# A change to a kernel

A Trainium2 kernel in Tile. Each change is traced through the code before it is run; then its result is given, and at the end why.

## The inputs

From the reference program:

~~~python
D_MODEL = 1024
BATCH = 1
SEQ = 256
DEPTH = 2
GRID_W = 64
CTX_LEN = 256
HEAD_DIM = 64
N_Q_HEADS = 8
N_KV_HEADS = 2
Q_PER_KV = N_Q_HEADS // N_KV_HEADS
ATTN_WIDTH = N_Q_HEADS * HEAD_DIM
KV_WIDTH = N_KV_HEADS * HEAD_DIM
N_FOURIER_GROUPS = 8
FOURIER_GROUP_DIM = 64
FOURIER_WIDTH = N_FOURIER_GROUPS * FOURIER_GROUP_DIM
MIX_WIDTH = ATTN_WIDTH + FOURIER_WIDTH
IN_WIDTH = ATTN_WIDTH + 2 * KV_WIDTH + FOURIER_WIDTH
WINDOW = 128
BLOCK = 128
FFN_HIDDEN = -(-8 * D_MODEL // (3 * 256)) * 256
ROPE_THETA = 10000.0
ROPE_PAIRS_PER_AXIS = HEAD_DIM // 4
RMS_EPS = 1e-6
N_MOD = 6
NEG_INF = -1e30
CHUNK = 64
D_RWKV = D_MODEL // 2
RWKV_HEAD = 64
RWKV_HEADS = D_RWKV // RWKV_HEAD
LORA_W = 64
LORA_A = 64
LORA_V = 32
LORA_G = 160
RWKV_GN_EPS = 64e-5
D_MLSTM = D_MODEL // 2
MLSTM_HEADS = 4
MLSTM_HEAD = D_MLSTM // MLSTM_HEADS
CONV_W = 4
MLSTM_NORM_EPS = 1e-5
D_FF = ((8 * D_MODEL // 3 + 255) // 256) * 256
NORM_EPS = 1e-6
HALF = 0.5
N_GATE = 2 * D_MODEL
def setup_inputs(seed=0):
    out = dict(first_inputs(seed))
    for name, value in second_inputs(seed + 1).items():
        if name != "x":
            out[name + "_2"] = value
    return out
def setup_inputs(seed=0):
    import zlib
    import numpy as np
    out = dict(_drawn_inputs(seed))
    spreads = {}
    factors = {'sink': 8.0,
     'rw_w_up_2': 4.106,
     'rw_a0_2': 3.311,
     'rw_k_k_2': 4.796,
     'rw_k_a_2': 2.863,
     'rw_gn_w_2': 3.502,
     'rw_gn_b_2': 7.171,
     'vres_bias_2': 62.32,
     'ml_conv_b_2': 8.0,
     'ml_i_bias_2': 64.0,
     'ml_norm_w_2': 3.248,
     'vres_down_2': 8.0,
     'vres_up_2': 8.0,
     'ffn2_norm_2': 3.263}
    for name, (base, spread) in spreads.items():
        noise = np.random.default_rng([zlib.crc32(name.encode()), seed]).standard_normal(out[name].shape)
        drawn = base * np.exp(spread * noise) if base else spread * noise
        out[name] = __import__('jax').numpy.asarray(drawn.astype(out[name].dtype))
    for name, factor in factors.items():
        out[name] = (out[name] * factor).astype(out[name].dtype)
    return out
~~~

## The kernel

This version passes the check below. Parts that the changes do not touch are left out, as marked.

~~~python
import math
from collections import deque
from contextlib import ExitStack
import numpy as np
import concourse.bass as bass
import concourse.tile as tile
from concourse import mybir
from concourse._compat import with_exitstack
from concourse.masks import make_identity
F32 = mybir.dt.float32
F32R = mybir.dt.float32r
AF = mybir.ActivationFunctionType
ALU = mybir.AluOpType
AX = mybir.AxisListType
P = 128
D = 1024
KT = D // P
S = 256
NH = 8
HD = 64
DFF = 2816
NB = DFF // P
CW = 2048
EPS = 1e-6
N_IN = 5928
N4 = 17
HELD = 6
FFN_PARTS = ((0, 8), (8, 8), (16, 6))
class Weights:
# ... lines 30 to 35 stand in the diff
        self.phase = 0
    def define(self, key, src, by):
        rows, cols = src.shape
        self.defs[key] = (src.rearrange("(k p) c -> p k c", p=P), rows // P, cols, by)
    def piece(self, key, j):
        _, kt, cols, by = self.defs[key]
        if by == "c":
            h = min(cols, CW // 2 // kt)
            return slice(0, kt), slice(j * h, min(cols, j * h + h))
        h = CW // 2 // cols
        return slice(j * h, min(kt, j * h + h)), slice(0, cols)
    def begin(self):
        if self.recording:
            return
        for n, (key, j, ph) in enumerate(self.order):
            if key not in self.first:
                self.first[key] = len(self.chunks)
                self.chunks.append(key)
# ... lines 54 to 64 stand in the diff
        return [z[:, : kt * cols].rearrange("p (k c) -> p k c", k=kt) for z in t]
    def _split(self):
        nc = self.nc
        key, j, ph = self.order[self.n_split]
        while self.n_raw < min(len(self.chunks), self.first[key] + 1 + self.raw_ahead):
            self._load()
        ks, cs = self.piece(key, j)
        src = self.raws[key][:, ks, cs]
        pool = self.more if self.more is not None and ph == self.phase and self.n_split % 2 else self.hl_pool
        hi, lo = self._tiles(pool, src.shape[1], src.shape[2])
        nc.scalar.copy(hi, src)
        nc.vector.tensor_tensor(lo, src, hi.bitcast(F32), op=ALU.subtract)
        self.his[self.n_split] = (hi, lo)
        self.n_split += 1
    def pump(self):
# ... lines 80 to 90 left out
class Fill:
    def __init__(self):
        self.gens = deque()
    def add(self, *gens):
        self.gens.extend(gens)
    def step(self, n=1):
        while n and self.gens:
            try:
                next(self.gens[0])
                n -= 1
            except StopIteration:
                self.gens.popleft()
    def drain(self):
        self.step(10**9)
class Net:
    def __init__(self, ctx, tc, I, order):
        self.tc, self.nc, self.I = tc, tc.nc, I
        nc = self.nc
        self.pp = ctx.enter_context(tc.tile_pool(name="pp", bufs=1))
        self.raw = ctx.enter_context(tc.tile_pool(name="raw", bufs=2))
        self.hl = ctx.enter_context(tc.tile_pool(name="hl", bufs=4))
        self.sm = ctx.enter_context(tc.tile_pool(name="sm", bufs=2))
        self.ps = ctx.enter_context(tc.tile_pool(name="ps", bufs=8, space=bass.MemoryType.PSUM))
        self.W = Weights(nc, self.raw, self.hl, order)
        self.fill = Fill()
        self.ident = self.pp.tile([P, P], F32, name="ident")
        make_identity(nc, self.ident)
# ... lines 118 to 123 stand in the diff
        t = pool.tile(shape, F32, name=name, tag=name)
        self.nc.gpsimd.dma_start(t, src)
        return t
    def mm3(self, out, a, b, start, stop):
        mm = self.nc.tensor.matmul
        mm(out, lhsT=a[0], rhs=b[0], start=start, stop=False)
        mm(out, lhsT=a[0], rhs=b[1], start=False, stop=False)
        mm(out, lhsT=a[1], rhs=b[0], start=False, stop=stop)
    def fm(self, w, hT, n, out, part=None):
        kt = w[0].shape[1]
        for k in part or range(kt):
            self.mm3(out, (w[0][:, k, :], w[1][:, k, :]), (hT[0][:, k, :n], hT[1][:, k, :n]), k == 0, k == kt - 1)
    def tm(self, out, hT, t, w, kk, k, kt):
        ts = slice(t * P, (t + 1) * P)
        self.mm3(out, (hT[0][:, k, ts], hT[1][:, k, ts]), (w[0][:, kk, :], w[1][:, kk, :]), k == 0, k == kt - 1)
    def split(self, hi, lo, src):
        self.nc.scalar.copy(hi, src)
        self.nc.vector.tensor_tensor(lo, src, hi.bitcast(F32), op=ALU.subtract)
    def small(self, tag, n=1):
        return self.sm.tile([P, n], F32, tag=tag, name=tag, bufs=4)
    def rstd(self, x):
# ... lines 145 to 148 left out
        nc.vector.tensor_scalar(ms, ss, 1.0 / D, EPS, op0=ALU.mult, op1=ALU.add)
# ... lines 150 to 154 left out
    def bc_row(self, pool, name, src, n=D, **kw):
        t = pool.tile([P, n], F32, name=name, tag=name, **kw)
        self.nc.gpsimd.dma_start(t, src.partition_broadcast(P))
        return t
    def define_ffn(self, key, wg, wu, wd, n):
        W = self.W
        for b in range(0, NB, 2):
            by = "k" if b == 0 and n == S else "c"
            for nm, w in (("g", wg), ("u", wu)):
                W.define((key, nm, b), w[:, b * P:(b + 2) * P], by)
        if n > S:
            for b0, nb in FFN_PARTS:
                for c in range(0, D, 512):
                    for k in range(b0, b0 + nb, 4):
                        m = min(4, b0 + nb - k)
                        W.define((key, "d", c, k), wd[k * P:(k + m) * P, c:c + 512], "k")
        else:
            for k in range(0, NB, 2):
                W.define((key, "d", k), wd[k * P:(k + 2) * P, :], "k")
    def ffn_big(self, pool, key, hT, done):
        nc, n = self.nc, 512
        width = FFN_PARTS[0][1]
        for pi, (b0, nb) in enumerate(FFN_PARTS):
            ah = pool.tile([P, width, n], F32R, tag="ah", name="ah")
# ... lines 179 to 184 stand in the diff
                ws = {}
                tail = last and c
                for j in range(nb):
                    if j % 2 == 0:
                        ws[j // 2] = self.W.get((key, "d", c, b0 + j // 4 * 4), j % 4 // 2)
                    if not tail:
                        for t in range(4):
                            self.tm(acc[t], (ah, al), t, ws[j // 2], j % 2, j, nb)
                for t in range(4):
                    if tail:
                        for j in range(nb):
                            self.tm(acc[t], (ah, al), t, ws[j // 2], j % 2, j, nb)
                    done(t, c, acc[t], pi == 0, last)
    def hidden(self, pool, key, hT, n, b, ah, al):
        nc = self.nc
        gs = []
        for j in range(2):
            pg = self.bank("pg")
            self.fm(self.W.get((key, "g", b), j), hT, n, pg[:, :n])
            sg = pool.tile([P, n], F32, tag="sg", name="sg", bufs=4)
            nc.scalar.activation(sg, pg[:, :n], AF.Silu)
            gs.append(sg)
        for j in range(2):
            pu = self.bank("pu")
            self.fm(self.W.get((key, "u", b), j), hT, n, pu[:, :n])
# ... lines 210 to 212 left out
    def ffn_small(self, pool, key, hT, ready, done):
        nc, W, n = self.nc, self.W, S
        W.phase += 1
        W.more = pool
        W.split_ahead = 5
# ... lines 218 to 228 left out
        for t in range(2):
            ready(t)
            pg = self.bank("pg")
            wg = wg or [W.get((key, "g", 0), j) for j in range(2)]
            for k in range(KT):
                self.tm(pg[:, :S], hT, t, wg[k // 4], k % 4, k, KT)
            sg = pool.tile([P, n], F32, tag="sg", name="sg", bufs=4)
            nc.scalar.activation(sg, pg[:, :S], AF.Silu)
            pu = self.bank("pu")
            wu = wu or [W.get((key, "u", 0), j) for j in range(2)]
# ... lines 239 to 248 left out
        hold = []
        for j in range(NB):
            hold.append((j, W.get((key, "d", j // 2 * 2), j % 2)))
            if NB - HELD <= j < NB - 1:
                continue
            for t in range(2):
                for jj, w in hold:
                    for c in (0, 512):
                        cs = slice(c, c + 512)
                        self.tm(acc[t, c], (ah, al), t, (w[0][:, :, cs], w[1][:, :, cs]), 0, jj, NB)
                if j == NB - 1:
                    for c in (0, 512):
                        done(t, c, acc[t, c])
            hold = []
# ... lines 263 to 269 stand in the diff
        nc.scalar.dma_start(cc, I["cc"])
        self.xc = [fp.tile([P, D], F32, name=f"xc{t}") for t in range(2)]
        selb = fp.tile([5, 2, P], F32, name="selb0")
# ... lines 273 to 281 stand in the diff
        self.split(self.cs[:, :, 0:2], self.cs[:, :, 2:4], s)
        self.selb = fp.tile([5, 2, P], F32R, name="selb")
        nc.vector.tensor_copy(self.selb, selb)
# ... lines 285 to 290 stand in the diff
        nc.gpsimd.dma_start(self.nsink, I["sink"].partition_broadcast(P))
# ... lines 292 to 298 stand in the diff
            for q in range(2):
                W.define(("ada", i, j, q), I["w_ada"][i, q * 512:(q + 1) * 512, j * 512:(j + 1) * 512], "k")
        w = I["w_in"][i]
        for c in range(0, 1280, 256):
            W.define(("in", i, c), w[:, c:c + 256], "k" if c < 768 else "c")
        for c in (0, 512):
# ... lines 305 to 314 stand in the diff
            self.modc[i] = self.fp.tile([P, 4, KT, 2], F32, tag=f"modc{i}", name="modc")
        rest = None
        for j in blocks:
            ps = self.bank("ada")
            for q in range(4):
                w = self.W.get(("ada", i, j, q // 2), q % 2)
                for k in range(2):
                    kk = 2 * q + k
                    mm(ps[:4, :], lhsT=self.cs[:, kk, :], rhs=w[0][:, k, :], start=kk == 0, stop=False)
                    mm(ps[:4, :], lhsT=self.cs[:, kk, :], rhs=w[1][:, k, :], start=False, stop=kk == 7)
                if q == 2 and rest:
                    self.ada_rest(i, *rest)
                yield
            rf = self.fp.tile([5, 512], F32, tag="rf", name="rf")
            nc.gpsimd.dma_start(rf[4:5, :], self.I["b_ada"][i:i + 1, j * 512:(j + 1) * 512])
            nc.scalar.copy(rf[:4, :], ps[:4, :])
            rh = self.fp.tile([5, 512], F32R, tag="rh", name="rh")
            rl = self.fp.tile([5, 512], F32R, tag="rl", name="rl")
            self.split(rh, rl, rf)
            rest = (j, rh, rl)
        self.ada_rest(i, *rest)
    def ada_rest(self, i, j, rh, rl):
        nc, mm = self.nc, self.nc.tensor.matmul
        vec, half = divmod(j, 2)
        if vec in (2, 5):
            for s in range(2):
                if (vec, s) not in self.G[i]:
# ... lines 342 to 345 left out
                gs = self.G[i][(vec, s)][:, half * 512:(half + 1) * 512]
# ... lines 347 to 353 left out
        w = {0: 0, 1: 1, 3: 2, 4: 3}[vec]
        dst = self.modc[i][:, w, half * 4:half * 4 + 4, :]
        src = pc[:, :8].rearrange("p (k s) -> p k s", s=2)
        if vec in (0, 3):
            nc.vector.tensor_copy(dst, src)
        else:
            gcol = self.gcols[:, i, 0 if vec == 1 else 1, half * 4:half * 4 + 4]
            nc.vector.scalar_tensor_tensor(dst, src, 1.0, gcol.unsqueeze(2).to_broadcast([P, 4, 2]), op0=ALU.add, op1=ALU.mult)
# ... lines 362 to 364 left out
        return xn
    def modulated(self, i, which, xn, s, hT, c0):
        nc = self.nc
        m = self.modc[i]
        for h in range(2):
            pt = self.bank("pt")
            for k in range(4):
                kk = 4 * h + k
                self.transpose(pt[:, k * P:(k + 1) * P], xn[:, kk * P:(kk + 1) * P])
            y = self.fp.tile([P, 4, P], F32, tag="y", name="y")
            sc = m[:, 2 * which + 1, 4 * h:4 * h + 4, s:s + 1].to_broadcast([P, 4, P])
            sh = m[:, 2 * which, 4 * h:4 * h + 4, s:s + 1].to_broadcast([P, 4, P])
            nc.vector.tensor_tensor(y, pt.rearrange("p (k t) -> p k t", k=4), sc, op=ALU.mult)
            nc.vector.tensor_tensor(y, y, sh, op=ALU.add)
# ... lines 379 to 385 stand in the diff
        for m in range(2):
            ps = self.bank("pf")
            nc.tensor.matmul(ps[:, :S], lhsT=self.dftg[:, m, :], rhs=w.rearrange("p a d -> p (a d)"), start=True, stop=True)
            v = ps[:, :S].rearrange("p (a d) -> p a d", d=HD)
            nc.scalar.copy(ab[0:64, :, m, 0:64], v[0:64])
            nc.scalar.copy(ab[64:128, :, m, 64:128], v[64:128])
        return ab
    def qkv(self, pm, i, hT, nqt, vt, k2, qs):
        nc = self.nc
        for c in (0, 256, 512):
            w = [self.W.get(("in", i, c), j) for j in range(2)]
            for t in range(4 if c == 512 else nqt):
                ps = self.bank("qkv")
                for k in range(KT):
                    self.tm(ps[:, :256], hT, t, w[k // 4], k % 4, k, KT)
                nh = 4 if c < 512 else 2
                nq = nh * HD
                if c == 512:
                    nc.scalar.copy(vt[:, t, :], ps[:, P:256])
                dup = pm.tile([P, 4, 2, HD], F32, tag="pe", name="dup", bufs=4)
                pv = ps[:, :nq].rearrange("p (h d) -> p h d", d=HD)
                if t >= 2:
# ... lines 408 to 415 stand in the diff
                        cv = rc[:, :nh, r::2].unsqueeze(2).to_broadcast([P, nh, 2, HD // 2])
                        sv = rs[:, :nh, 1 - r::2].unsqueeze(2).to_broadcast([P, nh, 2, HD // 2])
                        nc.vector.tensor_tensor(dup[:, :nh, :, r::2], cv, sv, op=ALU.add)
                pt = self.bank("qkT")
                for h in range(nh):
                    self.transpose(pt[:, h * P:(h + 1) * P], dup[:, h].rearrange("p a d -> p (a d)"))
                v = pt[:, :nh * P].rearrange("p (h t) -> p h t", h=nh)
                cols = slice(t * P, (t + 1) * P)
                if c == 512:
                    self.split(k2[0][:, :, cols], k2[1][:, :, cols], v)
                else:
                    dst = qs[:, c // HD:c // HD + 4, cols]
                    nc.scalar.copy(dst, v)
                    nc.vector.tensor_tensor(dst[64:128], v[64:128], dst[64:128].bitcast(F32), op=ALU.subtract)
    def fourier(self, pm, i, hT, nu, fab, out):
        nc, mm = self.nc, self.nc.tensor.matmul
        uT = pm.tile([P, 4, 512], F32, tag="uT", name="uT")
        g = 2 if nu == 512 else 4
        for c in (768, 1024):
            for j in range(2):
                b = (c - 768) // P + j
                ps = self.bank("pu")
                w = self.W.get(("in", i, c), j)
                for k in range(0, KT, g):
                    self.fm(w, hT, nu, ps[:, :nu], range(k, k + g))
                    yield
                nc.scalar.copy(uT[:, b, :nu], ps[:, :nu])
        mixT = out()
        for s in range(nu // S):
            uab = pm.tile([P, 2, 4, 256], F32, tag="uab", name="uab")
            for t in range(2):
                for b2 in range(2):
                    ps = self.bank("uab")
                    for b in range(2):
                        bb = 2 * b2 + b
                        mm(ps[:, b * 256:(b + 1) * 256], lhsT=uT[:, bb, (2 * s + t) * P:(2 * s + t + 1) * P], rhs=fab[:, bb].rearrange("p m d -> p (m d)"), start=True, stop=True)
                    nc.scalar.copy(uab[:, t, 2 * b2:2 * b2 + 2, :].rearrange("p b c -> p (b c)"), ps)
                    yield
            for b in range(4):
                ps = self.bank("four")
                for t in range(2):
                    for m in range(2):
                        mm(ps[:, :S], lhsT=uab[:, t, b, m * P:(m + 1) * P], rhs=self.dft[:, t, m, :], start=t + m == 0, stop=t + m == 2)
                    yield
                self.split(mixT[0][:, 4 + b, s * S:(s + 1) * S], mixT[1][:, 4 + b, s * S:(s + 1) * S], ps[:, :S])
    def attention(self, pm, i, nqt, vt, k2, qs, place, steps):
# ... lines 462 to 464 left out
        def scores(n):
# ... lines 466 to 473 left out
            nm = self.sm.tile([P, 4], F32, tag="nm", name="nm", bufs=6)
            nc.vector.tensor_reduce(nm[:, 0:1], ps[:, :nk], axis=AX.X, op=ALU.max)
            ns = self.nsink[:, i, h:h + 1]
            nc.vector.tensor_scalar(nm[:, 1:2], nm[:, 0:1], -0.125, ns, op0=ALU.mult, op1=ALU.min)
            pe = pm.tile([P, 512], F32, tag="pe", name="pe", bufs=4)
            nc.scalar.activation(pe[:, :nk], ps[:, :nk], AF.Exp, bias=nm[:, 1:2], scale=0.125, accum_out=nm[:, 2:3])
            nc.scalar.activation(nm[:, 3:4], ns, AF.Exp, bias=nm[:, 1:2], scale=-1.0)
            if h == 0:
                live["rden", t] = self.sm.tile([P, NH], F32, tag="rden", name="rden", bufs=3)
            nc.vector.tensor_tensor(live["rden", t][:, h:h + 1], nm[:, 2:3], nm[:, 3:4], op=ALU.add)
            live[n] = pe
        def turn(n):
# ... lines 486 to 491 left out
            pts = pm.tile([P, 512], F32, tag="pts", name="pts", bufs=2)
            nc.scalar.copy(pts[:, :nk], pt[:, :nk])
            live["T", n] = pts
        def values(n):
            t, h = units[n]
            nk, k0 = (512, 0) if t < 2 else (256, 256)
            pts = live.pop(("T", n))
# ... lines 499 to 501 left out
            for j in range(nk // P):
                mm(pv[:, h * HD:(h + 1) * HD], lhsT=pts[:, j * P:(j + 1) * P], rhs=vt[:, k0 // P + j, h // 4 * HD:(h // 4 + 1) * HD], start=j == 0, stop=j == nk // P - 1)
            if h == NH - 1:
                rden = live.pop(("rden", t))
                nc.vector.reciprocal(rden, rden)
                at = pm.tile([P, 512], F32, tag="at", name="at", bufs=2)
                nc.vector.tensor_tensor(at.rearrange("p (h d) -> p h d", d=HD), pv.rearrange("p (h d) -> p h d", d=HD), rden.unsqueeze(2).to_broadcast([P, NH, HD]), op=ALU.mult)
                late.append((t, at))
        def finish():
            while late and place:
                t, at = late.pop(0)
                ps = self.bank("aT")
                for b in range(4):
                    self.transpose(ps[:, b * P:(b + 1) * P], at[:, b * P:(b + 1) * P])
# ... lines 516 to 518 left out
        for n in range(N + 3):
# ... lines 520 to 526 left out
            self.fill.step(steps)
        self.fill.drain()
        finish()
    def post_part(self, i, vec, t, c, ps, m, ss):
# ... lines 531 to 533 left out
        g = self.G[i][(vec, t // 2)][:, c:c + 512]
        nc.vector.tensor_tensor(m[:, c:c + 512], ps, g, op=ALU.mult)
    def post_end(self, m, ss, x):
        nc = self.nc
        ms, r = self.small("ms"), self.small("rstd")
        nc.vector.tensor_scalar(ms, ss[:, 0:1], 1.0 / D, EPS, op0=ALU.mult, op1=ALU.add)
        nc.vector.scalar_tensor_tensor(ms, ss[:, 1:2], 1.0 / D, ms, op0=ALU.mult, op1=ALU.add)
        nc.gpsimd.tensor_tensor(r, ms, self.mhalf[:, 0:1], op=ALU.pow)
        nc.vector.scalar_tensor_tensor(x, m, r, x, op0=ALU.mult, op1=ALU.add)
    def first_layer(self, i):
        nc, tc, I = self.nc, self.tc, self.I
        both = i == 0
        xs = self.x + self.xc
        nqt = 4 if both else 2
        n = nqt * P
        f = {}
# ... lines 550 to 558 stand in the diff
                xn[t] = self.normed(xs[t])
                if t:
                    self.modulated(i, 0, xn[t - 1], (t - 1) // 2, hT, (t - 1) * P)
            fab = self.four_weights(pm, i)
            self.modulated(i, 0, xn[3], 1, hT, 3 * P)
            vt = pm.tile([P, 4, P], F32, tag="v", name="v")
            k2 = [pm.tile([P, 2, 512], F32R, tag=f"k2{a}", name=f"k2{a}") for a in range(2)]
            qs = pm.tile([P, NH, 512], F32R, tag="qs", name="qs")
            self.qkv(pm, i, hT, nqt, vt, k2, qs)
            place = []
# ... lines 569 to 579 stand in the diff
                acc = [self.bank("wo") for _ in range(nqt)]
                w = []
                for k2_ in range(4):
                    w.append(self.W.get(("out", i, c, k2_ // 2 * 4), k2_ % 2))
                    if c == 0:
# ... lines 585 to 590 stand in the diff
                            self.tm(acc[t], mixT, t, w[k // 2], k % 2, k, KT)
                    self.post_part(i, 2, t, c, acc[t], mt[:, t, :], ss[t])
                    if c:
                        self.post_end(mt[:, t, :], ss[t], xs[t])
        with ExitStack() as ctx:
            pf = ctx.enter_context(tc.tile_pool(name=f"ffn{i}", bufs=1))
            hT = [pf.tile([P, KT, n], F32R, tag=f"hT{a}", name=f"hT{a}") for a in range(2)]
            f = pf.tile([P, nqt, D], F32, tag="f", name="f")
            ss = {t: self.small("ss2", 2) for t in range(nqt)}
            if both:
                xn = {}
                for t in range(4):
# ... lines 603 to 610 stand in the diff
                    if first:
                        nc.scalar.copy(dst, ps)
                    else:
                        nc.vector.tensor_tensor(dst, ps, dst, op=ALU.add)
                    if last:
                        self.post_part(i, 5, t, c, dst, f[:, t, :], ss[t])
                        if c:
                            self.post_end(f[:, t, :], ss[t], xs[t])
                self.ffn_big(pf, ("ffn", i), hT, done)
                self.fill.drain()
            else:
                xn = [self.normed(xs[t]) for t in range(2)]
                def ready(t):
                    self.modulated(i, 1, xn[t], 0, hT, t * P)
                def done(t, c, ps):
# ... lines 626 to 629 left out
    def setup_second(self, sp):
        nc, I = self.nc, self.I
        self.sp = sp
        const = lambda name, shape: self.const(sp, name, shape, I[name])
        self.c2 = const("c2", [P, 2, NC2])
        mu = self.c2[:, :, C2["mu"]:C2["mu"] + 15]
        self.om = sp.tile([P, 2, 15], F32, name="om")
        nc.vector.tensor_scalar(self.om, mu, -1.0, 1.0, op0=ALU.mult, op1=ALU.add)
        self.hsel = const("hsel", [P, 4, 8])
        self.hbc = const("hbc", [8, 4, P])
        self.cen = const("cen", [P, P])
        self.blk = const("blk", [P, P])
        self.gtm = const("gtm", [P, 2, HD])
        self.lvl = const("lvl", [P, 6, P])
        self.tri = const("tri", [P, S])
        self.rst = const("rst", [P, S])
        self.sel4 = const("sel4", [4, 4, P])
        self.one4 = sp.tile([4, S], F32, name="one4")
        nc.gpsimd.memset(self.one4, 1.0)
        self.v0 = sp.tile([P, HD + 4 * S], F32, name="v0")
    def col(self, l, name, b=0, p=slice(0, P)):
# ... lines 651 to 657 stand in the diff
            r, xn = self.rstd(self.x[t])
            self.nc.vector.scalar_tensor_tensor(xn, self.x[t], r, self.g, op0=ALU.mult, op1=ALU.mult)
            xns.append(xn)
        if n + 1 < len(self.gains):
            self.gain(n + 1)
        return xns
    def turned(self, xn, t, hT):
        for h in range(2):
            pt = self.bank("pt")
            for k in range(4):
                kk = 4 * h + k
                self.transpose(pt[:, k * P:(k + 1) * P], xn[:, kk * P:(kk + 1) * P])
            v = pt.rearrange("p (k t) -> p k t", k=4)
            ks, cs = slice(4 * h, 4 * h + 4), slice(t * P, (t + 1) * P)
            self.split(hT[0][:, ks, cs], hT[1][:, ks, cs], v)
    def define_second(self, l):
        I, W = self.I, self.W
        w1, w2, wi = I["ffn1_w_in_2"][l], I["ffn2_w_in_2"][l], I["w_in_2"][l]
        self.define_ffn(("f1", l), w1[:, :DFF], w1[:, DFF:], I["ffn1_w_out_2"][l], S)
        self.define_ffn(("f2", l), w2[:, :DFF], w2[:, DFF:], I["ffn2_w_out_2"][l], S)
        for c in list(range(0, 1792, 256)) + list(range(1824, 2848, 256)) + [3360, 3616] + list(range(3880, 5928, 256)):
            W.define(("in2", l, c), wi[:, c:c + 256], "c")
        for k in (0, 4):
            W.define(("mv", l, k), wi[k * P:(k + 4) * P, 2848:3360], "k")
        W.define(("small", l), I["wsm"][l], "c")
        for nm, w in (("a", I["br_a_2"][l]), ("b", I["br_b_2"][l])):
            for c in (0, 512):
                W.define(("br", l, nm, c), w[:, c:c + 512], "c")
        for c in (0, 512):
            for k in (0, 4):
                W.define(("wo", l, c, k), I["w_out_2"][l, k * P:(k + 4) * P, c:c + 512], "k")
    def half_ffn(self, key, n):
        nc = self.nc
        with ExitStack() as ctx:
            pf = ctx.enter_context(self.tc.tile_pool(name=f"{key[0]}{key[1]}", bufs=1))
            hT = [pf.tile([P, KT, S], F32R, tag=f"hT{a}", name=f"hT{a}") for a in range(2)]
            xn = self.gained(n)
            def done(t, c, ps):
                xs = self.x[t][:, c:c + 512]
                nc.vector.scalar_tensor_tensor(xs, ps, 0.5, xs, op0=ALU.mult, op1=ALU.add)
            self.ffn_small(pf, key, hT, lambda t: self.turned(xn[t], t, hT), done)
    def rsqrt_rows(self, pool, ps, scale, eps, clamp):
        nc = self.nc
        n = ps.shape[0]
        t = lambda nm: pool.tile([n, S], F32, tag="row", name=nm, bufs=6)
        m, y, z = t("rq_m"), t("rq_y"), t("rq_z")
        nc.vector.tensor_scalar(m, ps, scale, eps, op0=ALU.mult, op1=ALU.max if clamp else ALU.add)
        nc.scalar.activation(y, m, AF.Ln)
        nc.scalar.activation(y, y, AF.Exp, scale=-0.5)
        nc.vector.tensor_tensor(z, y, y, op=ALU.mult)
        nc.vector.tensor_tensor(z, z, m, op=ALU.mult)
        nc.vector.tensor_scalar(z, z, -0.5, 1.5, op0=ALU.mult, op1=ALU.add)
        nc.vector.tensor_tensor(y, y, z, op=ALU.mult)
        return y
    def mixer(self, l, n):
# ... lines 713 to 721 stand in the diff
                self.mixer(l, n)
            else:
                self.half_ffn(("f1" if k == 0 else "f2", l), n)
    def finish(self, out):
        for t, y in enumerate(self.gained(6)):
            self.nc.sync.dma_start(out[t * P:(t + 1) * P, :], y)
def flat(t):
    return t.rearrange("p a b -> p (a b)")
class Mixer:
    def __init__(self, net, l, pm):
        self.net, self.l, self.pm, self.nc = net, l, pm, net.nc
        nc = net.nc
        self.mm, self.tt, self.ts, self.stt = nc.tensor.matmul, nc.vector.tensor_tensor, nc.vector.tensor_scalar, nc.vector.scalar_tensor_tensor
        self.act, self.bank = nc.scalar.activation, net.bank
        self.col = lambda name, b=0, p=slice(0, P): net.col(l, name, b, p)
    def f4(self, name, shape=(P, 4, S), dt=F32):
        return self.pm.tile(list(shape), dt, tag="f4", name=name, bufs=N4)
    def run(self, n):
        net, l = self.net, self.l
        self.hT = [self.pm.tile([P, KT, S], F32R, tag=f"hT{a}", name=f"hT{a}") for a in range(2)]
# ... lines 742 to 745 left out
        fill = Fill()
        self.gate = {}
        fill.add(self.gates("b", 4904), self.gates("a", 3880))
        for _ in self.memory():
            fill.step(1)
        fill.drain()
        fill.add(self.branch_out("b", self.yb))
        self.scan(fill)
        fill.drain()
        self.output()
    def proj(self, c, j):
        ps = self.bank("pj")
        self.net.fm(self.net.W.get(("in2", self.l, c), j), self.hT, S, ps[:, :S])
        return ps[:, :S]
    def shift_mix(self, dst, ps, b, p=slice(0, P)):
        mu = self.net.c2[p, self.l, C2["mu"] + b:C2["mu"] + b + 1]
        self.nc.scalar.mul(dst, ps, self.net.om[p, self.l, b:b + 1])
        self.stt(dst[:, 1:], ps[:, :S - 1], mu, dst[:, 1:], op0=ALU.mult, op1=ALU.add)
    def values_mem(self, xn):
        net, nc = self.net, self.nc
# ... lines 766 to 768 left out
        for t in range(2):
            net.turned(xn[t], t, self.hT)
            w = w or [net.W.get(("mv", self.l, j // 2 * 4), j % 2) for j in range(4)]
# ... lines 772 to 775 left out
    def recurrent_inputs(self):
        net, nc, l, act, mm, tt = self.net, self.nc, self.l, self.act, self.mm, self.tt
# ... lines 778 to 782 left out
        for t, nm in ((lup, "lup"), (gup, "gup"), (sup, "sup")):
            nc.gpsimd.dma_start(t, net.I[nm][l])
# ... lines 785 to 804 left out
        net.fm(net.W.get(("small", l), 0), self.hT, S, psm[:, :S])
# ... lines 806 to 809 left out
        row = lambda nm: self.pm.tile([4, S], F32, tag="row", name=nm, bufs=6)
        li, lf, la = row("li"), row("lf"), row("la")
        self.ts(li, psm[0:4, :S], self.col("ib", 0, slice(0, 4)), None, op0=ALU.add)
        fb = self.col("fb", 0, slice(32, 36))
        self.ts(lf, psm[32:36, :S], fb, 0.0, op0=ALU.add, op1=ALU.min)
# ... lines 815 to 824 left out
        if l == 1:
# ... lines 826 to 832 left out
            tt(vf[:, HD:], vf[:, HD:], d, op=ALU.add)
        self.r, self.k, self.a, self.sg, self.vf, self.gg = r, k, a, sg, vf, gg
        self.li, self.lf, self.la = li, lf, la
    def prepare(self):
        net, nc, act, mm, tt, f4 = self.net, self.nc, self.act, self.mm, self.tt, self.f4
# ... lines 838 to 840 left out
        for b in range(4):
            nc.vector.tensor_tensor_scan(c[:, b, :], net.rst, sg[:, b, :], 0.0, op0=ALU.mult, op1=ALU.add)
# ... lines 843 to 855 left out
        for b in range(4):
            self.ts(kp[:, b, :], a[:, b, :], -1.0, self.col("ka", b), op0=ALU.add, op1=ALU.mult)
        self.stt(flat(kp), flat(kp), 1.0, flat(k), op0=ALU.add, op1=ALU.mult)
# ... lines 859 to 880 left out
        for b2 in range(2):
            ps = self.bank("bv")
            for b in range(2):
                bb = 2 * b2 + b
                rb = self.pm.tile([P, P], F32, tag="rs", name="rb", bufs=3)
# ... lines 886 to 888 left out
    def memory_inputs(self):
        act, f4 = self.act, self.f4
        self.ml = ml = [f4("mq"), f4("mk")]
        for s in range(2):
            for b in range(4):
# ... lines 894 to 897 left out
                for j in range(3):
                    sh = 3 - j
                    self.stt(dst[:, sh:], ps[:, :S - sh], cw(j), dst[:, sh:], op0=ALU.mult, op1=ALU.add)
# ... lines 901 to 906 left out
    def gates(self, nm, c0):
        self.gate[nm] = gate = [self.f4("gate0"), self.f4("gate1")]
# ... lines 909 to 911 left out
    def branch_out(self, nm, y):
        net = self.net
        for b2 in range(4):
            w = net.W.get(("br", self.l, nm, b2 // 2 * 512), b2 % 2)
            for j in range(2):
# ... lines 917 to 920 left out
                gs = self.gate[nm][b // 4][:, b % 4, :]
                self.tt(gs, gs, ps[:, :S], op=ALU.mult)
                yield
    def memory(self):
        net, nc, act, mm, tt, stt, pm = self.net, self.nc, self.act, self.mm, self.tt, self.stt, self.pm
# ... lines 926 to 930 left out
        nc.vector.tensor_tensor_scan(fc, net.one4, lf, 0.0, op0=ALU.mult, op1=ALU.add)
# ... lines 932 to 934 left out
        nm = pm.tile([4, S], F32, tag="row", name="nm", bufs=6)
        stt(nm, fc, -1.0, gm, op0=ALU.mult, op1=ALU.subtract)
        yield
        pg = self.bank("gcol")
        for t in range(2):
            net.transpose(pg[:, t * 4:t * 4 + 4], li[:, t * P:(t + 1) * P])
            net.transpose(pg[:, 8 + t * 4:12 + t * 4], nm[:, t * P:(t + 1) * P])
# ... lines 942 to 947 left out
        def weights(h):
            pa = self.bank("negG")
            mm(pa[:, :S], lhsT=net.sel4[:, h, :], rhs=gm, start=True, stop=True)
            E[h] = pm.tile([P, 384], F32, tag="nl", name="E", bufs=3)
            stt(E[h][:, :S], pa[:, :S], gc[:, 0, 0, h:h + 1], net.tri, op0=ALU.add, op1=ALU.min)
            stt(E[h][:, S:], pa[:, P:S], gc[:, 0, 1, h:h + 1], net.tri[:, :P], op0=ALU.add, op1=ALU.min)
# ... lines 954 to 959 left out
        def values(h):
# ... lines 961 to 965 left out
            den = pm.tile([P, 2], F32, tag="den", name="den", bufs=2)
# ... lines 967 to 970 left out
            st6 = pm.tile([P, 2, 6], F32, tag="st6", name="st6", bufs=2)
# ... lines 972 to 994 left out
    def scan(self, fill):
# ... lines 996 to 1001 left out
        while active:
            for _ in range(len(active)):
# ... lines 1004 to 1016 left out
            if n > 1:
                fill.step(1)
    def inverse(self, p):
        net, nc, mm, tt, pm = self.net, self.nc, self.mm, self.tt, self.pm
# ... lines 1021 to 1039 left out
        def masked(n):
            t = pm.tile([P, 4, P], F32, tag="nl", name="nl", bufs=3)
# ... lines 1042 to 1044 left out
        tt(za, net.ident.unsqueeze(1).to_broadcast([P, 4, P]), n0, op=ALU.subtract)
# ... lines 1046 to 1067 left out
        for lv in range(1, 6):
# ... lines 1069 to 1071 left out
            qs = pm.tile([P, 4, P], F32, tag="qs", name="qs", bufs=2)
# ... lines 1073 to 1089 left out
    def chain(self, p):
        net, nc, mm, pm, kr, yT = self.net, self.nc, self.mm, self.pm, self.kr, self.yT
        uvb, kq, zn = self.uvb[p], self.kq[p], self.zn[p]
        st = None
        for c in range(4):
# ... lines 1095 to 1101 left out
            rs = pm.tile([P, P], F32, tag="rs", name="rs", bufs=3)
            nc.scalar.copy(rs, ps[:, :P])
            yield
            ps = self.bank("W")
            mm(ps[:, :P], lhsT=zn[:, c], rhs=rs, start=True, stop=True)
# ... lines 1107 to 1109 left out
            if c < 3:
# ... lines 1111 to 1114 left out
                new = pm.tile([P, P], F32, tag="st", name="st", bufs=5)
# ... lines 1116 to 1125 left out
    def norm(self, pairs):
        net, nc, mm, tt, stt, act = self.net, self.nc, self.mm, self.tt, self.stt, self.act
        yT = self.yT
        sq = self.pm.tile([P, 2, S], F32, tag="nl", name="sq", bufs=3)
# ... lines 1130 to 1146 left out
        for n, p in enumerate(pairs):
            y = yT[:, p, :]
            stt(y, y, self.col("gw", p), ps[:, n * S:(n + 1) * S], op0=ALU.mult, op1=ALU.mult)
            stt(y, y, self.col("gb", p), self.bv[:, p, :], op0=ALU.add, op1=ALU.add)
# ... lines 1151 to 1153 left out
    def output(self):
        net, l, gate = self.net, self.l, self.gate
        for _ in self.branch_out("a", self.ya):
            pass
        uT = [self.pm.tile([P, KT, S], F32R, tag=f"hT{a}", name=f"uT{a}") for a in range(2)]
        for b in range(8):
            ga, gb = (gate[x][b // 4][:, b % 4, :] for x in "ab")
            self.tt(ga, ga, gb, op=ALU.add)
            net.split(uT[0][:, b, :], uT[1][:, b, :], ga)
        for c in (0, 512):
            acc = [self.bank("wo") for _ in range(2)]
            w = []
            for j in range(4):
                w.append(net.W.get(("wo", l, c, j // 2 * 4), j % 2))
# ... lines 1168 to 1171 left out
            for t in range(2):
# ... lines 1173 to 1176 left out
                self.tt(xs, acc[t], xs, op=ALU.add)
# ... lines 1178 to 1181 left out
def host_first(inputs):
# ... lines 1183 to 1186 left out
    out["ctx"] = a["ctx"].reshape(S, D)
    out["cc"] = np.ascontiguousarray(np.stack([a["c"].reshape(D), a["c_ctx"]], 0).reshape(2, KT, P).transpose(2, 1, 0))
    for k in ("w_ada", "b_ada", "norm_post_mix", "norm_post_ffn", "w_in", "w_out", "w_gate", "w_up", "w_down", "sink"):
# ... lines 1190 to 1232 left out
def host_second(inputs):
    a = {k: np.asarray(v) for k, v in inputs.items()}
    out = {}
    for k in ("ffn1_norm_2", "ffn1_w_in_2", "ffn1_w_out_2", "mix_norm_2", "w_in_2", "br_a_2", "br_b_2", "w_out_2", "ffn2_norm_2", "ffn2_w_in_2", "ffn2_w_out_2", "final_norm_2"):
# ... lines 1237 to 1246 left out
    for l in range(2):
# ... lines 1248 to 1250 left out
        for n, src in (("w0", "rw_w0_2"), ("a0", "rw_a0_2"), ("kk", "rw_k_k_2"), ("ka", "rw_k_a_2"), ("rk", "rw_r_k_2"), ("gw", "rw_gn_w_2"), ("gb", "rw_gn_b_2"), ("cw", "ml_conv_w_2"), ("cb", "ml_conv_b_2"), ("nw", "ml_norm_w_2")):
            put(l, n, a[src][l])
# ... lines 1253 to 1296 left out
    out["tri"] = tri
    rst = np.ones((P, S), f)
    rst[:, ::HD] = 0
    out["rst"] = rst
    sel4 = np.zeros((4, 4, P), f)
    for h in range(4):
        sel4[h, h] = -1
    out["sel4"] = sel4
    return out
@with_exitstack
def tile_kernel(ctx: ExitStack, tc: tile.TileContext, I, out: bass.AP, order=None):
    net = Net(ctx, tc, I, order)
    for l in range(2):
        net.define_first(l)
# ... lines 1311 to 1317 stand in the diff
    net.second_block()
    net.finish(out)
    return net.W.order
class _Found(Exception):
    pass
def use_order(make):
    nc, aps, out = make()
    try:
        with tile.TileContext(nc) as tc:
            found = _Found()
            found.order = tile_kernel(tc, aps, out)
            raise found
    except _Found as f:
        return f.order
# ... lines 1332 to 1347 left out
~~~

## The check

Each version is built for the chip and then run in the instruction-level simulator with its race detector on. The run must end, and the outputs must be finite and agree with the reference within bounds. A version can fail by a data race, a semaphore race, a deadlock, NaN or inf, wrong values, a read of memory that it has not written, or a refusal by the build. The simulator fills memory that was never written with NaN and refuses most reads of bytes that still belong to an earlier tile. Tile gives a tile its slot at its first write; tiles of one tag take their slots in the order in which the code first writes them, while other ready work may be reordered; a deadlock over slots is found when the kernel is built. The race detector takes semaphore waits and drains, with what follows from them, as order. Queue order serves between TensorE's matmuls and transposes, except in the row-tile case below; on another engine it does not order a compute instruction's write after an earlier compute instruction's read, whatever the distance. It also counts as data races, when nothing orders them, two engines on one PSUM bank and 32-partition quadrant, reads included; two matmuls from different row tiles of one tiling mode into one bank and quadrant; and two Pool instructions in which different Q7 cores both read or both write the same 16 partitions, the cores being counted from each operand's start partition. A wait on an engine's compute instruction covers its earlier compute instructions. Most reads of SBUF or PSUM bytes last written under another tensor's name are refused, padding included.

## Change 1, to the kernel above

~~~diff
--- before.py
+++ after.py
@@ -30,6 +30,7 @@
     def __init__(self, nc, raw_pool, hl_pool, order):
         self.nc, self.raw_pool, self.hl_pool = nc, raw_pool, hl_pool
         self.more, self.raw_ahead, self.split_ahead = None, 1, 3
+        self.early = None
         self.defs, self.recording, self.order = {}, order is None, order or []
         self.chunks, self.first, self.raws, self.his = [], {}, {}, {}
         self.n_raw = self.n_split = self.n_get = 0
@@ -54,11 +55,19 @@
     def _load(self):
         key = self.chunks[self.n_raw]
         src, kt, cols, _ = self.defs[key]
-        t = self.raw_pool.tile([P, CW], F32, tag="wr", name="wr")
+        if self.early is not None:
+            t = self.early.tile([P, CW], F32, name=f"we{self.n_raw}")
+        else:
+            t = self.raw_pool.tile([P, CW], F32, tag="wr", name="wr")
         v = t[:, : kt * cols].rearrange("p (k c) -> p k c", k=kt)
         self.nc.sync.dma_start(v, src)
         self.raws[key] = v
         self.n_raw += 1
+    def load_early(self, pool, n):
+        self.early = pool
+        for _ in range(min(n, len(self.chunks))):
+            self._load()
+        self.early = None
     def _tiles(self, pool, kt, cols):
         bufs = 4 if pool is self.hl_pool else 3
         t = [pool.tile([P, CW // 2], F32R, tag=f"w{x}", name=f"w{x}", bufs=bufs) for x in "hl"]
@@ -118,6 +127,7 @@
         self.mhalf = self.pp.tile([P, 16], F32, name="mhalf")
         nc.gpsimd.memset(self.mhalf, -0.5)
         self.x = [self.pp.tile([P, D], F32, name=f"x{t}") for t in range(2)]
+        self.gains = [I[n][l] for l in range(2) for n in ("ffn1_norm_2", "mix_norm_2", "ffn2_norm_2")] + [I["final_norm_2"]]
     def bank(self, name="bank"):
         return self.ps.tile([P, 512], F32, tag="bank", name=name)
     def const(self, pool, name, shape, src):
@@ -179,6 +189,7 @@
             al = pool.tile([P, width, n], F32R, tag="al", name="al")
             for b in range(0, nb, 2):
                 self.hidden(pool, key, hT, n, b0 + b, ah[:, b:b + 2, :], al[:, b:b + 2, :])
+                self.fill.step(5)
             last = pi == len(FFN_PARTS) - 1
             for c in range(0, D, 512):
                 acc = [self.bank("pd") for _ in range(4)]
@@ -263,7 +274,7 @@
         W.phase += 1
         W.more = None
         W.split_ahead = 3
-    def setup_first(self, fp):
+    def setup_first(self, fp, early):
         nc, I = self.nc, self.I
         self.fp = fp
         cc = fp.tile([P, KT, 2], F32, name="cc")
@@ -273,9 +284,11 @@
         nc.scalar.dma_start(selb, I["selb"])
         selc = fp.tile([5, 2], F32, name="selc0")
         nc.scalar.dma_start(selc, I["selc"])
+        self.W.load_early(early, 8)
         for t in range(2):
-            nc.scalar.dma_start(self.x[t], I["x"][t * P:(t + 1) * P, :])
-            nc.scalar.dma_start(self.xc[t], I["ctx"][t * P:(t + 1) * P, :])
+            nc.sync.dma_start(self.x[t], I["x"][t * P:(t + 1) * P, :])
+        for t in range(2):
+            nc.sync.dma_start(self.xc[t], I["ctx"][t * P:(t + 1) * P, :])
         s = fp.tile([P, KT, 2], F32, name="sc")
         nc.scalar.activation(s, cc, AF.Silu)
         self.cs = fp.tile([P, KT, 4], F32R, name="cs")
@@ -285,6 +298,9 @@
         self.selc = fp.tile([5, 2], F32R, name="selc")
         nc.vector.tensor_copy(self.selc, selc)
         self.gcols = self.const(fp, "gcols", [P, 2, 2, KT], I["gcols"])
+        self.G, self.modc = [{}, {}], [None, None]
+    def setup_rest(self):
+        nc, I, fp = self.nc, self.I, self.fp
         self.rope = self.const(fp, "rope", [P, 2, 2, HD], I["rope"])
         self.amask = self.const(fp, "amask", [P, 2, P], I["amask"])
         self.nsink = fp.tile([P, 2, NH], F32, name="nsink")
@@ -292,7 +308,6 @@
         nc.vector.tensor_scalar_mul(self.nsink, self.nsink, -1.0)
         self.dft = self.const(fp, "dft", [P, 2, 2, S], I["dft"])
         self.dftg = self.const(fp, "dftg", [P, 2, P], I["dftg"])
-        self.G, self.modc = [{}, {}], [None, None]
     def define_first(self, i):
         I, W = self.I, self.W
         for j in range(12):
@@ -305,10 +320,9 @@
             for k in (0, 4):
                 W.define(("out", i, c, k), I["w_out"][i, k * P:(k + 4) * P, c:c + 512], "k")
         self.define_ffn(("ffn", i), I["w_gate"][i], I["w_up"][i], I["w_down"][i], 512 if i == 0 else S)
-    def load_gates(self, i, ctx_too):
-        for vec, nm in ((2, "norm_post_mix"), (5, "norm_post_ffn")):
-            for s in range(2 if ctx_too else 1):
-                self.G[i][(vec, s)] = self.bc_row(self.fp, f"G{vec}{s}", self.I[nm][i])
+    def load_gates(self, i, vec, n):
+        for s in range(n):
+            self.G[i][(vec, s)] = self.bc_row(self.fp, f"G{vec}{s}", self.I["norm_post_mix" if vec == 2 else "norm_post_ffn"][i])
     def ada(self, i, blocks):
         nc, mm = self.nc, self.nc.tensor.matmul
         if self.modc[i] is None:
@@ -379,7 +393,7 @@
             self.split(hT[0][:, 4 * h:4 * h + 4, c0:c0 + P], hT[1][:, 4 * h:4 * h + 4, c0:c0 + P], y)
     def four_weights(self, pool, i):
         nc = self.nc
-        w = pool.tile([P, 4, HD], F32, tag="wf", name="wf")
+        w = pool.tile([P, 512], F32, tag="at", name="wf", bufs=2)[:, :4 * HD].rearrange("p (a d) -> p a d", a=4)
         nc.gpsimd.dma_start(w, self.I["w_fourier"][i])
         ab = pool.tile([P, 4, 2, P], F32, tag="fab", name="fab")
         nc.gpsimd.memset(ab, 0.0)
@@ -408,8 +422,8 @@
                     nc.scalar.copy(dup[:, :nh], pv.unsqueeze(2).to_broadcast([P, nh, 2, HD]))
                 else:
                     tb = [self.rope[:, t, a, :].unsqueeze(1).to_broadcast([P, nh, HD]) for a in range(2)]
-                    rc = self.fp.tile([P, 4, HD], F32, tag="rc", name="rc")
-                    rs = self.fp.tile([P, 4, HD], F32, tag="rs", name="rs")
+                    rcs = pm.tile([P, 2, 4, HD], F32, tag="pts", name="rcs", bufs=2)
+                    rc, rs = rcs[:, 0], rcs[:, 1]
                     nc.vector.tensor_tensor(rc[:, :nh], pv, tb[0], op=ALU.mult)
                     nc.vector.tensor_tensor(rs[:, :nh], pv, tb[1], op=ALU.mult)
                     for r in range(2):
@@ -550,9 +564,11 @@
         with ExitStack() as ctx:
             pm = ctx.enter_context(tc.tile_pool(name=f"mix{i}", bufs=1))
             if both:
-                self.fill.add(self.ada(0, range(0, 4)))
-                self.fill.drain()
-                self.load_gates(0, True)
+                for vec in (2, 5):
+                    self.load_gates(0, vec, 2)
+            else:
+                self.load_gates(1, 5, 1)
+                self.gain(0)
             hT = [pm.tile([P, KT, 512], F32R, tag=f"hT{a}", name=f"hT{a}") for a in range(2)]
             xn = {}
             for t in range(4):
@@ -569,11 +585,11 @@
             def out():
                 place.extend(pm.tile([P, KT, 512], F32R, tag=f"hT{a}", name=f"mixT{a}") for a in range(2))
                 return place
-            if not both:
-                self.load_gates(1, False)
-            self.fill.add(self.fourier(pm, i, hT, n, fab, out), self.ada(i, range(4, 12)))
+            self.fill.add(self.fourier(pm, i, hT, n, fab, out), self.ada(i, range(4, 6) if both else range(10, 12)))
             self.attention(pm, i, nqt, vt, k2, qs, place, 2 if both else 3)
             mixT = place
+            if both:
+                self.fill.add(self.ada(0, range(6, 10)))
             mt = pm.tile([P, 4, D], F32, tag="qs", name="mt")
             ss = {t: self.small("ss2", 2) for t in range(nqt)}
             for c in (0, 512):
@@ -585,6 +601,7 @@
                         for t in range(nqt):
                             for k in range(2):
                                 self.tm(acc[t], mixT, t, w[k2_], k, 2 * k2_ + k, KT)
+                        self.fill.step(4)
                 for t in range(nqt):
                     if c:
                         for k in range(KT):
@@ -603,8 +620,9 @@
                     xn[t] = self.normed(xs[t])
                     if t:
                         self.modulated(i, 1, xn[t - 1], (t - 1) // 2, hT, (t - 1) * P)
-                self.fill.add(self.ada(1, range(0, 4)))
-                self.fill.step(10)
+                self.fill.drain()
+                self.load_gates(1, 2, 1)
+                self.fill.add(self.ada(0, range(10, 12)), self.ada(1, range(0, 10)))
                 self.modulated(i, 1, xn[3], 1, hT, 3 * P)
                 def done(t, c, ps, first, last):
                     dst = f[:, t, c:c + 512]
@@ -651,7 +669,7 @@
         return self.c2[p, l, C2[name] + b:C2[name] + b + 1]
     def gain(self, n):
         src = self.gains[n]
-        self.g = self.bc_row(self.sp, "gbc", src)
+        self.g = self.bc_row(self.pp, "gbc", src)
     def gained(self, n):
         xns = []
         for t in range(2):
@@ -713,9 +731,6 @@
         with ExitStack() as ctx:
             Mixer(self, l, ctx.enter_context(self.tc.tile_pool(name=f"mx{l}", bufs=1))).run(n)
     def second_block(self):
-        I = self.I
-        self.gains = [I[n][l] for l in range(2) for n in ("ffn1_norm_2", "mix_norm_2", "ffn2_norm_2")] + [I["final_norm_2"]]
-        self.gain(0)
         for n in range(6):
             l, k = divmod(n, 3)
             if k == 1:
@@ -1311,7 +1326,12 @@
         net.define_second(l)
     net.W.begin()
     with ExitStack() as first:
-        net.setup_first(first.enter_context(tc.tile_pool(name="fp", bufs=1)))
+        fp = first.enter_context(tc.tile_pool(name="fp", bufs=1))
+        with tc.tile_pool(name="early", bufs=1) as early:
+            net.setup_first(fp, early)
+            net.fill.add(net.ada(0, range(0, 4)))
+            net.fill.drain()
+            net.setup_rest()
         for l in range(2):
             net.first_layer(l)
     net.setup_second(ctx.enter_context(tc.tile_pool(name="sp", bufs=1)))
~~~

### Trace

1. Hunks in order.
 - `self.early`, `_load`, `load_early`: raw weight chunks 0..7 may go to tiles `we0..we7` of pool `early`, 8 KiB per partition each.
 - `Net.__init__`: `self.gains` is set there. `gain` now uses `self.pp`, tag `gbc`, 4 KiB.
 - `ffn_big`: `self.fill.step(5)` after each `hidden`.
 - `setup_first`/`setup_rest`: x and ctx loads move to `nc.sync`, and the rope, mask, sink and DFT constants come later.
 - `load_gates(i, vec, n)`: one vec per call, tags `G{vec}{s}` of `fp`.
 - `four_weights`: `wf` becomes a view of a tile of tag `at`. In `qkv`, `rc` and `rs` become halves of a tile of tag `pts`.
 - `first_layer`: the ada blocks are spread over attention, the output projection and the FFN.
 - `tile_kernel`: pool `early` encloses ada blocks 0..3 of layer 0.

2. Early chunks. `("ada", i, j, q)` has 4 k-rows by 512 columns, which is 2048 floats and fills `[P, CW]`. Blocks j = 0..3 with q = 0, 1 make 8 keys, matching `load_early(early, 8)`. While recording, `begin` returns before filling `chunks`, so `min(n, 0)` loads nothing. Afterwards `_load` continues from `n_raw = 8` with `early` set to None. The last early chunk is split before `fill.drain()` returns, since block 3 consumes it through `W.get`. Pool `early` therefore closes after the tracing of every reader, and Tile orders the reuse.

3. Constants. Do ada blocks 0..3 read anything now set in `setup_rest`? `ada` uses `self.cs` and `b_ada`; the printed part of `ada_rest` uses `modc` and `gcols`; all printed names are set in `setup_first`. Lines 347 to 353 are left out, but `selb`/`selc` are also set in `setup_first`. `G` and `modc` lists are created there too. `rope`, `amask`, `nsink` and `dft` are first needed in `qkv`, `attention` and `fourier`, after `setup_rest`.

4. Shapes. `wf` takes columns 0..255 of a `[P, 512]` tile and views them as (4, 64), all written by the DMA. `rcs` is 2*4*64 = 512 floats, equal to the `pts` tile. `rc[:, :nh]` is written before `rc[:, :nh, r::2]` is read. Both tags keep two buffers, and these tiles have no later reader.

5. Gates. Layer 0 loads all four `G` tiles before anything scales them. Blocks 4 and 5 (vec 2) run in attention's fill, which drains before `post_part(i, 2, ...)`. `load_gates(1, 2, 1)` re-uses tag `G20` after the last `post_part(0, 2, ...)`, a plain slot release. `load_gates(1, 5, 1)` comes after layer 0's FFN. Layer 1's blocks 10, 11 follow it. Order is right in each case.

6. FFN fill. `ada(0, 10..11)` gives 8 yields and `ada(1, 0..9)` gives 40, so 48 in all. The hiddens number 4 + 4 + 3 = 11, worth 55 steps. Layer 0's vec 5 is complete after the second hidden, well before `last` calls `post_part(i, 5, ...)`.

7. Now the fill in the output projection. `self.fill.add(self.ada(0, range(6, 10)))` is added to an empty queue, because `attention` ends with `self.fill.drain()`. `self.fill.step(4)` stands inside `if c == 0:`, once for each `k2_` in `range(4)`: 4 * 4 = 16 calls of `next`. No step occurs for c = 512.

8. How far do 16 calls go? In `ada`, each block yields after q = 0, 1, 2, 3, so four yields.
 - `k2_ = 0`: ends suspended at block 6, q = 3. Its `rf`, `rh`, `rl` are not made yet.
 - `k2_ = 1`: the first `next` finishes the tail of block 6 and enters block 7; q = 2 runs `ada_rest` for block 6; ends at block 7, q = 3.
 - `k2_ = 2`: block 7's rest is written at q = 2 of block 8; ends at block 8, q = 3.
 - `k2_ = 3`: block 8's rest is written at q = 2 of block 9; the sixteenth call stops at the yield of block 9, q = 3.
 The `rf`/`rh`/`rl` code of block 9 and the final `self.ada_rest(i, *rest)` remain unexecuted. `step` does not go on to StopIteration, since n has reached 0.

9. Does anything run them before use? Between the projection and the FFN loop the printed lines are `post_part`, `post_end`, the pool and tile calls and `xn = {}`. No step is among them. The loop is `xn[t] = self.normed(xs[t])`, then `if t: self.modulated(i, 1, xn[t - 1], ...)` for t = 1, 2, 3. Only after that loop comes the new `self.fill.drain()`. Just `modulated(i, 1, xn[3], ...)` stands behind the drain.

10. Bytes concerned. Block 9: `divmod(9, 2)` gives vec 4, half 1. `w` is 3, and the destination is `modc[0][:, 3, 4:8, :]`. Earlier blocks 0..3 wrote w = 0 and 1; blocks 6, 7 wrote w = 2; block 8 wrote `[:, 3, 0:4, :]`. Nothing else writes the last part, and `modc[0]` is made only once.
 In `modulated` with which = 1, h = 1, `sc = m[:, 3, 4:8, s:s + 1]`, which is that region. The VectorE multiply into `y` reads it for xn[0], xn[1] and xn[2], before its only writer in traced order. Tile derives dependencies from traced accesses, so the later write can only be held behind these reads; it cannot supply them. The bytes are unwritten, filled with NaN by the simulator.

11. Was this covered before the change? There `ada(0, range(4, 12))` was drained by attention, so all of `modc[0]` existed before the FFN. The split removed that cover for block 9 alone.

12. Remaining places. PSUM in the projection: 4 `wo` banks plus one `ada` bank and those of `ada_rest` fit 8 slots. Space in layer 0's mix: +4 KiB `gbc`, -2 KiB `rc`/`rs`, -1 KiB `wf`, a net 1 KiB; some tiles lie in omitted lines, so no total can be formed. The early phase has 64 KiB extra but no mix pool. New DMAs on `nc.sync` write whole tiles, with legal operands.

13. Weighing. The step count in 8 and the late drain in 9 make the read in 10 certain on every schedule: half of the scale columns for three token tiles is read before being written. The forecast is a read of never-written memory; a NaN report would be the same fault's consequence. Space is only a small residual risk.

Verdict before the run: it reads memory that it has not written, or goes out of bounds (chance of passing: 4 in 100).

### Result

The version read memory that it had not written, or went out of bounds.

~~~text
RuntimeError: Attempt to read data for sbuf tensor modc_124 (id: 28) accessed memory that's uninitialized
~~~

## Trying a fix

Steps 8 to 10 found this fault. The message's `modc_124` is the tile of `modc[0]`, whose `[:, 3, 4:8, :]` comes only from block 9's tail, traced behind `modulated` for `xn[0]`. The drain has to stand before that loop.

~~~diff
--- before.py
+++ after.py
@@ -616,4 +616,5 @@
             ss = {t: self.small("ss2", 2) for t in range(nqt)}
             if both:
+                self.fill.drain()
                 xn = {}
                 for t in range(4):
@@ -621,5 +622,4 @@
                     if t:
                         self.modulated(i, 1, xn[t - 1], (t - 1) // 2, hT, (t - 1) * P)
-                self.fill.drain()
                 self.load_gates(1, 2, 1)
                 self.fill.add(self.ada(0, range(10, 12)), self.ada(1, range(0, 10)))
~~~

The drain now traces block 9's copy, split and `ada_rest` before any `modulated(i, 1, ...)`, so all scale columns exist. All four `W.get` calls of block 9 already precede it, so the weight order stays, and no tile is added. Layer 1's blocks 0 to 9 need 40 yields after 8 for layer 0, within 55 steps plus the later drain. The remaining risk is a second fault in the moved loads or fills that the first one hid. Chance of passing: 88 in 100.

The patched version passed the check.

The pass confirms that tracing block 9's tail before the first `modulated` call closes the fault in the simulator; the patched version was not run on a chip. It cures the fault, since the scale columns are computed before they are read. The queue then holds only that tail, so what the drain gives up is the tail's place behind the first three token tiles. That the drain "has to stand before that loop" is too strict: whatever runs the tail before the first `modulated(i, 1, ...)` serves, such as a drain at the end of the projection, or one inside the loop ahead of the first `modulated` call.

## Why change 1 failed

A value must be written before its read: Tile orders the conflicting accesses that it is given in program order, and it cannot supply a value whose writer is traced after the reader. The rule rests on the order of the code, and the simulator's refusal agrees with it. Before the change, attention's own `self.fill.drain()` protected these lines. A chip would be harmed too (not run): the code multiplies by whatever those bytes held.

The trace in hindsight. The forecast was right. Steps 8 and 9 decided it, and step 10 named the bytes; all three hold. Step 3 leaned on left-out lines of `ada_rest`, and step 12 said that no space total could be formed. The first result settles that the build accepted the change. The pass of the patched version settles, for the simulator only, the doubts about `early`, the shared tags and the gate order.

To carry over. When generator work is spread over counted `step` calls, count the yields and check whether the code after the last yield runs before the first reader of what it writes. A drain placed after some of the readers does not cover them.
